# A change to a kernel

A Trainium2 kernel in raw Bass. Each change is traced through the code before it is run; then its result is given, and at the end why.

## The inputs

From the reference program:

~~~python
D_MODEL = 1024
BATCH = 1
SEQ = 512
DEPTH = 2
N_MIXERS = 2
N_MLA_LAYERS = (DEPTH + N_MIXERS - 1) // N_MIXERS
N_RNN_LAYERS = DEPTH // N_MIXERS
N_HEADS = 16
Q_LORA = 384
KV_LORA = 256
QK_NOPE = 64
QK_ROPE = 32
QK_HEAD = QK_NOPE + QK_ROPE
V_HEAD = 64
ROPE_THETA = 10000.0
Q_BLOCK = 128
D_RNN = D_MODEL
RNN_BLOCKS = 4
RNN_BW = D_RNN // RNN_BLOCKS
CONV_W = 4
LRU_C = 8.0
N_EXPERTS = 32
N_GROUPS = 8
EXPERTS_PER_GROUP = N_EXPERTS // N_GROUPS
TOP_K = 2
D_EXPERT = 512
MOE_BLOCK = 128
EPS = 1e-6
kernel_name = "hybrid_mla_rglru_grouped_moe_adaln"
~~~

The reference program's inputs, by name, type and shape:

~~~text
x: float32 [1, 512, 1024]
c: float32 [1, 1024]
positions: int32 [1, 512]
norm_mix: float32 [2, 1024]
norm_ffn: float32 [2, 1024]
w_ada: float32 [2, 1024, 6144]
b_ada: float32 [2, 6144]
mla_w_in: float32 [1, 1024, 672]
mla_q_a_norm: float32 [1, 384]
mla_kv_a_norm: float32 [1, 256]
mla_w_q_b: float32 [1, 384, 1536]
mla_w_kv_b: float32 [1, 256, 2048]
mla_q_norm: float32 [1, 96]
mla_k_norm: float32 [1, 96]
mla_w_o: float32 [1, 1024, 1024]
rnn_w_in: float32 [1, 1024, 2048]
rnn_conv_w: float32 [1, 4, 1024]
rnn_conv_b: float32 [1, 1024]
rnn_lam_f: float32 [1, 1024]
rnn_w_rf: float32 [1, 4, 256, 256]
rnn_b_rf: float32 [1, 1024]
rnn_w_if: float32 [1, 4, 256, 256]
rnn_b_if: float32 [1, 1024]
rnn_lam_b: float32 [1, 1024]
rnn_w_rb: float32 [1, 4, 256, 256]
rnn_b_rb: float32 [1, 1024]
rnn_w_ib: float32 [1, 4, 256, 256]
rnn_b_ib: float32 [1, 1024]
rnn_w_o: float32 [1, 1024, 1024]
w_router: float32 [1024, 32]
router_bias: float32 [32]
moe_w_gu: float32 [2, 32, 1024, 1024]
moe_w_dn: float32 [2, 32, 512, 1024]
~~~

## The kernel

This version passes the check below. Parts that the changes do not touch are left out, as marked.

~~~python
from contextlib import ExitStack
import numpy as np
import concourse.bass as bass
from concourse import mybir
P = 128
F32 = mybir.dt.float32
I32 = mybir.dt.int32
ALU = mybir.AluOpType
ACT = mybir.ActivationFunctionType
AX = mybir.AxisListType
D = 1024
SEQ = 512
KT = D // P
TT = SEQ // P
HALF = 512
# ... lines 16 to 37 left out
ROWS = 32
TILES = P // ROWS
QD = D // TILES
# ... lines 41 to 43 left out
FIXED = 4
CAP = [2, 2, 2, 2, 5, 4, 3, 3, 3] + [2] * (HEAVY - TRIPLE) + [1] * (NE - HEAVY)
FAR_STEP = 8
OVCOL = 85
NCOL = OVCOL + MAX_EXTRA
def column(o, j):
    return o + NE * min(j, 2) + FAR_STEP * max(j - 2, 0)
RUN = ([0, 1, 2, 3, 20, 9, 21, 8, 22, 10, 23, 7, 24, 11, 25, 5, 26, 12, 27, 4, 6]
       + list(range(13, HEAVY)) + [28, 29, 30, 31])
BLOCKS = [(o, j) for o in RUN for j in range(CAP[o])]
NB = len(BLOCKS)
NU = NB // TILES
assert sorted(RUN) == list(range(NE)) and NB == NU * TILES == sum(CAP)
assert max(column(o, j) for o, j in BLOCKS) < OVCOL
# ... lines 58 to 62 left out
PLACE = {_o: _n for _n, _o in enumerate(ORDER)}
RING = 3
IN_SLOT = [len(range(_s, NE, RING)) for _s in range(RING)]
# ... lines 66 to 78 stand in the diff
assert MORE_PLACE % RING == 0 and LAST[ORDER[MORE_PLACE]] <= MORE_BLOCK < BLOCKS.index((ORDER[MORE_PLACE + RING], 0))
VROW = {}
# ... lines 81 to 88 left out
STAGES = {}
OWNER = []
BANK = []
def _stage(name, owners, banks=None):
    STAGES[name] = len(OWNER)
    for n, owner in enumerate(owners):
        BANK.append(len(OWNER) % 8 if banks is None else banks[n])
        OWNER.append(owner)
# ... lines 97 to 106 left out
            _stage(f"tile{l}_{n - 4}", "AD", [2 * (n - 4), 2 * (n - 4) + 1])
# ... lines 108 to 122 left out
_stage("kv", "A" * 16, [0, 1, 2, 3, 4, 5, 6, 7, 2, 3, 4, 5, 6, 7, 6, 7])
_stage("gate0", "DDDD", [2, 3, 4, 5])
# ... lines 125 to 134 stand in the diff
for _b in range(NBLK):
    _stage(f"gate_r{_b}", "AA")
    if _b < NBLK - 1:
        _stage(f"xb{_b + 1}", "DD")
# ... lines 139 to 148 stand in the diff
def evacuated(g):
    who = OWNER[g]
    return who, sum(1 for o in OWNER[:g + 1] if o == who)
def trunk(nc, x, c, positions, norm_mix, norm_ffn, w_ada, b_ada, mla_w_in, mla_q_a_norm, mla_kv_a_norm,
# ... lines 153 to 156 left out
    with ctx:
        def sb(name, shape, dt=F32):
            return ctx.enter_context(nc.sbuf_tensor(name, shape, dt))
        def sem(name):
            return ctx.enter_context(nc.semaphore(name))
        ps = ctx.enter_context(nc.psum_tensor("ps", [P, 8, HALF], F32))
# ... lines 163 to 168 left out
        arena = sb("arena", [P, 18944])
        x_tok = sb("x_tok", [P, TT, D])
        gate_bc = sb("gate_bc", [P, 2, D])
        ident = sb("ident", [P, P])
        ones = sb("ones", [P, P])
        before = sb("before", [P, P])
# ... lines 175 to 186 left out
        scale_col = sb("scale_col", [P, 4, KT])
        shift_col = sb("shift_col", [P, 4, KT])
        ss = sb("ss", [P, TT])
        std = sb("std", [P, TT])
        rstd = sb("rstd", [P, TT])
# ... lines 192 to 197 left out
        up_e = sb("up_e", [P, TT, NE])
# ... lines 199 to 204 stand in the diff
        rs_small = sb("rs_small", [P, 6, TT])
        wtab = sb("wtab", [P, NCOL])
        tok_idx = sb("tok_idx", [P, NCOL], I32)
        order_i = sb("order_i", [P, 1], I32)
        idx_in = sb("idx_in", [P, 1], I32)
# ... lines 210 to 213 left out
        xn_dram = nc.dram_tensor("xn_dram", [SEQ, D], F32)
        cond_dram = nc.dram_tensor("cond_dram", [2 * 6, HALF], F32)
        xn_dram, cond_dram = xn_dram.ap(), cond_dram.ap()
        def view(t, off, *dims):
            n = 1
            for d in dims:
                n *= d
            v = t[:, off:off + n]
            if len(dims) == 2:
                v = v.rearrange("p (a b) -> p a b", a=dims[0])
            elif len(dims) == 3:
                v = v.rearrange("p (a b c) -> p a b c", a=dims[0], b=dims[1])
            assert len(dims) < 4
            return v
# ... lines 228 to 297 left out
        rt = [view(arena, 12800, TT, NE), view(arena, 12928, TT, NE), view(mla_small, 0, TT, NE),
# ... lines 299 to 305 stand in the diff
        ahead = view(arena, 15360, NE, NE)
# ... lines 307 to 313 left out
        slot_i = mla_small[:, 2 * NCOL:3 * NCOL].bitcast(I32)
# ... lines 315 to 317 left out
        acc1_first, acc1_next, acc1_last = view(ring_gu0, 0, 3 * D), view(ring_gu0, 6144, 2 * D), view(arena, 11264, D)
# ... lines 319 to 334 stand in the diff
        S = {}
        for name in (
# ... lines 337 to 340 left out
                "w_o_in", "angle_ready", "trig_ready", "lat_stat", "lat_scaled", "sq_ready", "sq_used", "qk_var",
                "qk_std", "rope_done", "qkn_ready", "qkT_made", "qT_ready", "kT_ready", "s_ready", "nmax_ready",
# ... lines 343 to 349 stand in the diff
                "y_ready", "lam_abs", "lam_exp"):
            S[name] = ctx.enter_context(nc.semaphore(name))
        OV = [{n: ctx.enter_context(nc.semaphore(f"more{l}_{n}")) for n in (
# ... lines 353 to 355 left out
        def bank(g):
            return ps[:, BANK[g], :]
        def chunk(u, k):
            return slice(k, D, KT) if u else slice(k * P, (k + 1) * P)
        def counts(value):
            return not (isinstance(value, int) and value <= 0)
        def emptied(g):
            who, n = evacuated(g)
            return S["a_free" if who == "A" else "d_free"], n
        def last_of(name, count):
# ... lines 366 to 373 stand in the diff
                n[0] += 1
                ins.then_inc(S[name], 1)
                eng.wait_ge(S[name], n[0])
# ... lines 377 to 385 left out
        GU = [view(ring_gu1, 0, KT, D), view(ring_gu0, 0, KT, D), view(arena, 0, KT, D)]
# ... lines 387 to 395 left out
        def landed(place, l):
            return (place // RING + 1 + IN_SLOT[place % RING] * l) * 16
        def gu_landed(place, l):
# ... lines 399 to 408 stand in the diff
            return moe_w_gu[l, e].rearrange("(p k) n -> p (k n)", k=KT)
# ... lines 410 to 412 left out
        def _(sp):
            def load_ada(n):
                ch, hf = divmod(n, 2)
# ... lines 416 to 537 left out
        def _(pool):
# ... lines 539 to 554 left out
            iota(row_id[:, :], [[0, TILES], [1, ROWS]], 0, 0)
# ... lines 556 to 561 stand in the diff
                then(g.memset(inv_freq[:, n:n + 1], float(np.float32(10000.0 ** (-n / RH)))))
# ... lines 563 to 590 left out
            for l in range(2):
# ... lines 592 to 600 left out
                        pool.sem_inc(S["gelu_ready"], 1)
# ... lines 602 to 635 stand in the diff
            pe.wait_ge(S["pool_const"], 1)
# ... lines 637 to 639 left out
            tr(bank(g)[:, 0:NVROW], vrows[:, :], ident[0:NVROW, 0:NVROW]).then_inc(S["unit"], 1)
# ... lines 641 to 697 left out
                    tile_logits(l, TT - 2).then_inc(S["unit"], 1)
                    tile_transposed(l, TT - 1)
                    fold_logits(l, 0, range(TT - 1))
                    tile_logits(l, TT - 1).then_inc(S["unit"], 1)
# ... lines 702 to 883 left out
            for l in range(2):
# ... lines 885 to 944 left out
                mm(later, before[:, :], chosen[:, 1:TT, :], start=True, stop=False)
# ... lines 946 to 974 stand in the diff
# ... lines 975 to 981 left out
# ... lines 982 to 996 stand in the diff
                        for s_ in range(TILES):
                            last = mm(ps[s_ * ROWS:(s_ + 1) * ROWS, pb, 0:2 * QF].rearrange("p (a b) -> p a b", a=2),
                                      rows[:, k, :], pair[:, :, s_, :], start=(k == 0), stop=(k == KT - 1))
                    return last
# ... lines 1001 to 1006 left out
                def block_down(n):
                    o, j = BLOCKS[n]
                    place = PLACE[o]
# ... lines 1010 to 1019 stand in the diff
                        for q in range(TILES):
                            part = slice(q * ROWS, (q + 1) * ROWS)
# ... lines 1022 to 1038 left out
                def more_blocks():
                    o = OV[l]
                    pe.wait_ge(S["more_ready"], l + 1)
                    n_more = pe.value_load(more_i[0:1, 31:32], min_val=0, max_val=MAX_EXTRA)
# ... lines 1043 to 1055 stand in the diff
                                for half in range(2):
                                    for i in (2 * half, 2 * half + 1):
                                        last = to_tokens(4, i % 2, i, [(more_hot, more_yo)])
                                    last.then_inc(o["combined"], 1)
                                    pe.wait_ge(o["added"], u * 2 + half + 1)
                    pe.sem_inc(S["more_pe"], 1)
                pe.sem_inc(OV[l]["dn_done"], 1)
# ... lines 1063 to 1069 stand in the diff
                        pe.wait_ge(S["combine_added"], 4 * NPAIR * l + 2 * (n - TILES))
# ... lines 1071 to 1100 stand in the diff
                        combine(p, half)
# ... lines 1102 to 1113 left out
        def _(act):
# ... lines 1115 to 1274 left out
            for l in range(2):
# ... lines 1276 to 1328 left out
                    for part, g in mine(f"tile{l}_{i}", 2, "A"):
# ... lines 1330 to 1350 left out
                if l == 0:
# ... lines 1352 to 1354 left out
                    act.wait_ge(S["a_free"], evacuated(STAGES["cond1"] + 2)[1])
                    by_tile = cond_dram.rearrange("(n s) c -> s n c", s=TILES)
                    for s_ in range(TILES):
                        act.dma_start(by_tile[s_:s_ + 1], cond_rows[s_ * ROWS:s_ * ROWS + 1, :, :]
# ... lines 1359 to 1381 stand in the diff
                    act.dma_start(shift_col[:, 3, :], chunk_of(3).rearrange("(p k) -> p k", k=KT)).then_inc(S["cond_in"], 16)
                    act.dma_start(scale_col[:, 3, :], chunk_of(4).rearrange("(p k) -> p k", k=KT)).then_inc(S["cond_in"], 16)
                    act.dma_start(gate_bc[:, 0, :], chunk_of(2).partition_broadcast(P)).then_inc(S["cond_in"], 16)
# ... lines 1385 to 1391 left out
                def more_blocks():
                    o = OV[l]
                    act.wait_ge(S["more_ready"], l + 1)
                    act.wait_ge(S["dn_done"], base + MORE_BLOCK + 1)
                    n_more = act.value_load(more_i[0:1, 31:32], min_val=0, max_val=MAX_EXTRA)
                    with act.Fori(0, 2) as group:
                        with act.If(n_more > group * GROUP):
# ... lines 1399 to 1405 stand in the diff
                                A(hsil[:, 0, :], ps[:, 2, 0:QF], ACT.Silu).then_inc(o["sil"], 1)
# ... lines 1407 to 1424 stand in the diff
            v = nc.vector
            def ada_half(n):
                ch, hf = divmod(n, 2)
# ... lines 1428 to 1431 left out
                for k in range(4):
                    w = ada_buf(n)[:, k, :]
                    ck = c_act[:, 4 * hf + k:4 * hf + k + 1]
                    if hf == 0 and k == 0:
                        ins = v.tensor_scalar(acc, w, ck, None, ALU.mult)
# ... lines 1437 to 1470 left out
                v.tensor_copy(dst[:, :], bank(g)[:, 0:width]).then_inc(S["d_free"], 1)
# ... lines 1472 to 1504 left out
                v.tensor_copy(lat[:, i, HALF:LAT], bank(g)[:, 0:LAT - HALF]).then_inc(S["d_free"], 1)
# ... lines 1506 to 1611 left out
                    v.tensor_copy(gate_bc[:, 0, n * HALF:(n + 1) * HALF], bank(g)).then_inc(S["d_free"], 1)
# ... lines 1613 to 1707 left out
                (_, g), = mine(f"tile{l}_{i}", 2, "D")
                dve.wait_ge(S["unit"], g + 1)
                v.tensor_copy(xT[:, i % 2, HALF:2 * HALF], bank(g)).then_inc(S["d_free"], 1)
# ... lines 1711 to 1723 left out
                v.tensor_copy(lgT[:, (TT - 1) * P:SEQ], bank(g)[:, (TT - 1) * P:SEQ]).then_inc(S["d_free"], 1)
# ... lines 1725 to 1745 left out
            for l in range(2):
                if l == 1:
# ... lines 1748 to 1764 left out
                            v.tensor_copy(xb_pad[:, m, 2:2 + SEQ], bank(g)).then_inc(S["d_free"], 1)
# ... lines 1766 to 1781 left out
                    for b in range(NBLK):
# ... lines 1783 to 1798 left out
                        for dr in range(2):
# ... lines 1800 to 1806 left out
                            for m in range(2):
                                n = 2 * dr + m
                                rev = slice(None, None, -1) if dr else slice(None)
                                ins = v.tensor_tensor_scan(rc_s[:, n, rev], r_s[:, n, rev], i_s[:, n, rev], 0.0,
# ... lines 1811 to 1821 left out
# ... lines 1822 to 1835 stand in the diff
                    dve.wait_ge(S["dn_done"], base + n + 1)
                    v.scalar_tensor_tensor(out=yo[:, n % 4, :], in0=ps[:, dn_bank(n), 0:QD], scalar=wtab[:, col:col + 1],
                                           in1=gate_bc[:, 1, l * QD:(l + 1) * QD], op0=ALU.mult, op1=ALU.mult
                                           ).then_inc(S["yo_ready"], 1)
                def hmid_out(n):
                    dve.wait_ge(S["sil_ready"], base + n + 1)
                    v.tensor_tensor(hmid[:, n % 2, :], hsil[:, n % 2, :], ps[:, gu_bank(n), QF:2 * QF], ALU.mult
                                    ).then_inc(S["hmid_ready"], 1)
                    if base + n >= 2:
                        dve.wait_ge(S["dn_done"], base + n - 1)
                    dve.wait_ge(S["hmid_ready"], base + n + 1)
                    v.transpose(hmidT[:, n % 2, :], hmid[:, n % 2, :].rearrange("p (f k) -> p k f", k=FT)
                                ).then_inc(S["hmidT_ready"], 1)
# ... lines 1849 to 1886 left out
# ... lines 1887 to 1899 stand in the diff
                                            op0=ALU.mult, op1=ALU.add))
                v.tensor_copy(cnt, bank(g)[:, 0:NE]).then_inc(S["d_free"], 1)
# ... lines 1902 to 1905 left out
                v.scalar_tensor_tensor(out=flat(row_at), in0=flat(blk), scalar=-float(ROWS),
# ... lines 1907 to 1931 stand in the diff
# ... lines 1932 to 1935 left out
# ... lines 1936 to 1941 stand in the diff
# ... lines 1942 to 1944 left out
# ... lines 1945 to 1950 stand in the diff
                row8, col8, sc8, wt8, den = (pick8[:, n, :] for n in range(5))
                then(v.tensor_tensor(sel, both, by_choice(row_at), ALU.mult))
# ... lines 1953 to 1959 stand in the diff
                then(v.reciprocal(den[:, 0:TT], den[:, 0:TT]))
                for k in range(2):
                    ins = v.tensor_tensor(wt8[:, k * TT:(k + 1) * TT], sc8[:, k * TT:(k + 1) * TT], den[:, 0:TT], ALU.mult)
                then(ins)
                def hots(ns):
                    for n in ns:
                        v.tensor_scalar(hot_row[:, n, :], row_id[:, :], row8[:, n:n + 1], None, ALU.is_equal)
                        v.tensor_scalar(hot_col[:, n, 0:NCOL], col_id[:, 0:NCOL], col8[:, n:n + 1], val[:, n:n + 1],
                                        ALU.is_equal, ALU.mult)
# ... lines 1969 to 1978 stand in the diff
                v.tensor_copy(wtab[:, :], bank(gs_)[:, NCOL:2 * NCOL])
                then(v.tensor_scalar(empty, bank(gs_)[:, 0:NCOL], 0.0, float(SKIP), ALU.is_equal, ALU.mult))
                v.scalar_tensor_tensor(out=slot, in0=bank(gs_)[:, 0:NCOL], scalar=-1.0, in1=empty, op0=ALU.add,
# ... lines 1982 to 1990 stand in the diff
# ... lines 1991 to 1997 left out
                    v.tensor_copy(more_i[:, 31:32], cum[0:1, NE - 1:NE]).then_inc(S["more_ready"], 1)
# ... lines 1999 to 2004 left out
                def more_blocks():
                    o = OV[l]
                    dve.wait_ge(S["more_ready"], l + 1)
                    n_more = dve.value_load(more_i[0:1, 31:32], min_val=0, max_val=MAX_EXTRA)
# ... lines 2009 to 2014 stand in the diff
                                dve.wait_ge(o["hmid"], ub + 1)
                                v.transpose(hmidT[:, 0, :], hmid[:, 0, :].rearrange("p (f k) -> p k f", k=FT)
                                            ).then_inc(o["hmidT"], 1)
                                dve.wait_ge(o["dn_done"], ub + 2)
# ... lines 2019 to 2034 left out
                        tile_added(4, i % 2, i).then_inc(S["combine_added"], 1)
                def tokens_hot(n):
                    c_ = column(*BLOCKS[n])
                    v.tensor_scalar(tok_hot[n % 4], col_id[:, :], tok_f[:, c_:c_ + 1], None, ALU.is_equal
                                    ).then_inc(S["tok_hot_ready"], 1)
                for n in range(NB):
                    if n == MORE_BLOCK + 1:
                        down_out(n - 1)
# ... lines 2043 to 2055 stand in the diff
                        added(NPAIR - 2, 1)
# ... lines 2057 to 2060 left out
                    if n not in (0, TILES, MORE_BLOCK + 1, NB - 1):
# ... lines 2062 to 2071 stand in the diff
                    dve.wait_ge(S["unit"], STAGES[f"last{l}"] + 2 * (i + 1))
                    tile_added(4 * ((i + 1) % 2), 0, i).then_inc(S["combine_added"], 1)
                    dve.wait_ge(S["combine_added"], 4 * NPAIR * l + 4 * (NPAIR - 1) + i + 1)
# ... lines 2075 to 2078 left out
                dve.sem_inc(S["d_free"], 8)
# ... lines 2080 to 2102 left out
~~~

## The check

Each version is built for the chip and then run in the instruction-level simulator with its race detector on. The run must end, and the outputs must be finite and agree with the reference within bounds. A version can fail by a data race, a semaphore race, a deadlock, NaN or inf, wrong values, a read of memory that it has not written, or a refusal by the build. The simulator fills memory that was never written with NaN and refuses most reads of bytes that still belong to an earlier tile.

## Change 1, to the kernel above

~~~diff
--- before.py
+++ after.py
@@ -66,13 +66,13 @@
 LAST = {_o: max(n for n, b in enumerate(BLOCKS) if b[0] == _o) for _o in ORDER}
 NPAIR = NB // 2
 EARLY = TILES
+NPICK = 2 * FIXED
 COMBINED = {n: [((n - TILES) // 2, n % 2)] for n in range(TILES, NB - 4)}
 COMBINED[NB - 4] = [(NPAIR - 4, 0)]
 COMBINED[NB - 3] = [(NPAIR - 4, 1), (NPAIR - 3, 0)]
 COMBINED[NB - 2] = [(NPAIR - 3, 1)]
 MORE_PLACE = 12
 MORE_UNIT = 5
-MORE_SET = MORE_UNIT % 2
 MORE_BLOCK = TILES * MORE_UNIT + TILES - 1
 assert [PLACE[BLOCKS[n][0]] for n in (NB - 2, NB - 1)] == [NE - 2, NE - 1] and (NE - 2) % RING == 0
 assert sum(COMBINED.values(), []) == [(p, h) for p in range(NPAIR - 2) for h in range(2)]
@@ -125,10 +125,7 @@
 _project_and_route(0)
 _stage("cond1", "AAA", [3, 4, 5])
 _stage("rank0", "DD", [6, 7])
-_stage("picks0_0", "AD", [2, 3])
-_stage("picks0_1", "A", [4])
 _stage("slots0", "D", [4])
-_stage("picks0_2", "A", [7])
 _stage("last0", "D" * 8, range(8))
 _stage("norm2", "AD" * 4)
 _stage("xb0", "DD")
@@ -139,10 +136,7 @@
     _stage(f"rg{_b}", "A" * 8)
 _project_and_route(1)
 _stage("rank1", "DD", [6, 7])
-_stage("picks1_0", "AD", [2, 3])
-_stage("picks1_1", "A", [4])
 _stage("slots1", "D", [4])
-_stage("picks1_2", "A", [7])
 _stage("last1", "D" * 8, range(8))
 def before_in_bank(g):
     return max((n for n in range(g) if BANK[n] == BANK[g]), default=-1)
@@ -199,6 +193,7 @@
         down_g = sb("down_g", [P, TT, NG])
         keyadd = sb("keyadd", [P, NE])
         pidx = sb("pidx", [P, 1])
+        pquart = sb("pquart", [P, 1])
         row_id = sb("row_id", [P, P])
         col_id = sb("col_id", [P, SEQ])
         val = sb("val", [P, 2 * TT])
@@ -299,7 +294,6 @@
               view(mla_small, 128, TT, NE), view(arena, 13056, TT, NE), view(arena, 13184, TT, NE),
               view(mla_small, 256, TT, NE), view(mla_small, 384, TT, NE), view(mla_big, 0, TT, NE)]
         picked_hot = [view(arena, 12288, TT, P), view(gate_bc[:, 0, :], HALF, TT, P)]
-        picked_rows = [arena[:, 13312:13312 + D], gate_bc[:, 0, :]]
         chosen = view(arena, 16640, TT, NE)
         chosen_sums = view(arena, 16640, TT, TT * NE)
         keys = view(arena, 16800, TT, FIXED)
@@ -319,16 +313,18 @@
         acc1 = [acc1_first[:, n * D:(n + 1) * D] for n in range(3)] + [acc1_next[:, n * D:(n + 1) * D] for n in range(2)]
         acc1 = acc1 + [acc1_last]
         xn_moe = view(arena, 12288, TT, D)
-        xg = view(arena, 12288, D)
-        xgT = view(arena, 14336, 2, KT, P)
+        xg = view(arena, 12288, 4, QD)
+        xgT = view(arena, 14336, 4, KT, ROWS)
         yo = view(arena, 16384, 4, QD)
         hsil = view(arena, 17408, 2, QF)
         hmid = view(arena, 17664, 2, QF)
         hmidT = view(arena, 17920, 2, P)
         tok_f = view(mla_big, TT * NE, NCOL)
-        tok_hot = [view(arena, 13312, SEQ), view(arena, 13824, SEQ), gate_bc[:, 1, HALF:D], view(arena, 18176, SEQ)]
-        more_yo = view(arena, 18688, QD)
-        more_hot = gate_bc[:, 0, 0:HALF]
+        tok_hot = [view(arena, 13312, SEQ), view(arena, 13824, SEQ), gate_bc[:, 1, HALF:D], view(arena, 15360, SEQ)]
+        more_hot = view(arena, 15872, SEQ)
+        more_yo = view(arena, 18176, QD)
+        more_xg = view(arena, 18432, QD)
+        more_xgT = view(arena, 18688, KT, ROWS)
         lam_c = sb("lam_c", [P, 2, KT])
         lam_m2 = view(lam_t.rearrange("p a b -> p (a b)"), 0, 2, KT)
         first_s = sb("first_s", [P, 4])
@@ -343,7 +339,7 @@
                 "p_ready", "spread_done", "spread_out", "pT_made", "pT_a", "pT_d", "pv_done", "rrec_ready", "o_done", "router_in",
                 "scores_ready", "route_ready", "pre_ready", "picks_ready", "std_ready", "mix_std", "mix_rstd", "mix_a", "mix_d", "cond_saved", "cond_in", "chosen_ready", "order_ready", "hot_ready", "xn_saved0", "xn_saved1", "xn_saved2", "xn_saved3",
                 "slots_ready", "more_ready", "gathered", "tok_hot_ready", "combined", "combine_added",
-                "gu_in0", "gu_in1", "gu_in2", "dn_in0", "dn_in1", "dn_in2", "gu_done", "dn_done", "xT_made",
+                "gu_in0", "gu_in1", "gu_in2", "dn_in0", "dn_in1", "dn_in2", "gu_done", "dn_done", "picked", "rows_turned",
                 "xT_a", "xT_d", "sil_ready", "hmid_ready", "hmidT_ready", "yo_ready", "stage_in0", "stage_in1",
                 "stage_in2", "stage_used", "acc1_zero", "acc1_bias", "out_done",
                 "wx_in", "wg_in", "wr_in", "xc_ready", "gz_ready", "gs_ready", "gelu_ready", "t_ready", "p_ready1", "rc_ready", "st_ready",
@@ -366,8 +362,6 @@
             return {OWNER[g]: g for g in range(STAGES[name], STAGES[name] + count)}.values()
         def mine(name, count, who):
             return [(n, STAGES[name] + n) for n in range(count) if OWNER[STAGES[name] + n] == who]
-        def picked_bank(l, t, hf):
-            return STAGES[f"picks{l}_{t + hf}"] if t else STAGES[f"picks{l}_0"] + hf
         def in_order(eng, name):
             n = [0]
             def then(ins):
@@ -399,10 +393,11 @@
             return landed(place, l) + (16 * (FT + l) if place % RING == RING - 1 else 0)
         def dn_landed(place, l):
             return landed(place, l) + (16 * (FT - 1) if place % RING == 0 else 0)
+        xn_quarters = xn_dram.rearrange("t (s d) -> (t s) d", s=TILES)
         def gu_bank(n):
-            return 5 if n < EARLY and n % 2 else 2
+            return (5 if n < EARLY else 0) if n % 2 else 2
         def dn_bank(n):
-            return 6 if n < EARLY and n % 2 else 3
+            return (6 if n < EARLY else 1) if n % 2 else 3
         def gone(place, l):
             return NB * l + LAST[ORDER[place]] + 1
         def gu_rows(l, e):
@@ -556,6 +551,8 @@
             iota(col_id[:, :], [[1, SEQ]], 0, 0)
             iota(pidx[:, :], [[0, 1]], 0, 1)
             iota(keyadd[:, :], [[-1, NE]], NE - 1, 0)
+            for q in range(TILES):
+                then(g.memset(pquart[q * ROWS:(q + 1) * ROWS, :], float(q)))
             for e in range(FIXED):
                 then(g.memset(keyadd[:, e:e + 1], float(32768 << (FIXED - 1 - e))))
             for n in range(RH):
@@ -602,34 +599,34 @@
                 for i in range(TT):
                     pool.wait_ge(S[f"xn_saved{i}"], 16 * (l + 1))
                 pool.wait_ge(S["slots_ready"], l + 1)
-                def gather(t):
-                    pool.wait_ge(S["xT_made"], NU * l + (1 if t == 2 else t))
-                    for q in range(TILES):
-                        col = column(*BLOCKS[TILES * t + q])
-                        part = slice(q * ROWS, (q + 1) * ROWS)
-                        g.indirect_dma_start(xg[part, :], None, xn_dram,
-                                             bass.IndirectOffsetOnAxis(ap=tok_idx[0:ROWS, col:col + 1], axis=0),
-                                             bounds_check=SEQ - 1, oob_is_err=False).then_inc(S["gathered"], 16)
-                for t in range(2, MORE_UNIT + 2):
-                    gather(t)
+                def gather(n):
+                    col = column(*BLOCKS[n])
+                    if n < NPICK + 4:
+                        pool.wait_ge(S["picked"], NPICK * (l + 1))
+                    else:
+                        pool.wait_ge(S["rows_turned"], NB * l + n - 3)
+                    g.indirect_dma_start(xg[:, n % 4, :], None, xn_quarters,
+                                         bass.IndirectOffsetOnAxis(ap=tok_idx[:, col:col + 1], axis=0),
+                                         bounds_check=TILES * SEQ - 1, oob_is_err=False).then_inc(S["gathered"], 16)
+                for n in range(NPICK, MORE_BLOCK + 1):
+                    gather(n)
                 o = OV[l]
                 pool.wait_ge(S["more_ready"], l + 1)
-                pool.wait_ge(S["xT_made"], NU * l + MORE_UNIT + 2)
                 n_more = pool.value_load(more_i[0:1, 31:32], min_val=0, max_val=MAX_EXTRA)
                 with pool.Fori(0, 2) as group:
                     with pool.If(n_more > group * GROUP):
                         with pool.Fori(group * GROUP, group * (MAX_EXTRA - GROUP) + GROUP) as u:
-                            g.tensor_copy(idx_in[0:ROWS, :], tok_idx[0:ROWS, bass.ds(u + OVCOL, 1)]).then_inc(o["idx"], 1)
+                            g.tensor_copy(idx_in[:, :], tok_idx[:, bass.ds(u + OVCOL, 1)]).then_inc(o["idx"], 1)
                             pool.wait_ge(o["idx"], u + 1)
                             pool.sem_inc(S["pool_step"], 1)
-                            g.indirect_dma_start(xg[0:ROWS, :], None, xn_dram,
-                                                 bass.IndirectOffsetOnAxis(ap=idx_in[0:ROWS, :], axis=0),
-                                                 bounds_check=SEQ - 1, oob_is_err=False).then_inc(o["gathered"], 16)
+                            g.indirect_dma_start(more_xg, None, xn_quarters,
+                                                 bass.IndirectOffsetOnAxis(ap=idx_in[:, :], axis=0),
+                                                 bounds_check=TILES * SEQ - 1, oob_is_err=False).then_inc(o["gathered"], 16)
                             pool.wait_ge(o["gathered"], u * 16 + 16)
                             pool.wait_ge(o["xT_made"], u + 1)
                             pool.sem_inc(S["pool_step"], 1)
-                for t in range(MORE_UNIT + 2, NU):
-                    gather(t)
+                for n in range(MORE_BLOCK + 1, NB):
+                    gather(n)
         @block.tensor
         def _(pe):
             mm, tr = nc.tensor.matmul, nc.tensor.transpose
@@ -946,29 +943,22 @@
                 pe.wait_ge(S["pre_ready"], l + 1)
                 mm(bank(g)[:, 0:NE], ones[:, :], chosen_sums[:, 3, 0:NE], start=True, stop=True).then_inc(S["unit"], 1)
                 mm(later, ones[:, :], chosen_sums[:, 0:TT - 1, 0:NE], start=False, stop=True).then_inc(S["unit"], 1)
-                def pick_rows(t, hf):
-                    g = picked_bank(l, t, hf)
-                    pe.wait_ge(*emptied(before_in_bank(g)))
+                base = NB * l
+                def pick(b):
+                    e, half = divmod(b, 2)
+                    if b >= 2:
+                        pe.wait_ge(S["rows_turned"], base + b - 1)
                     for i in range(TT):
-                        pe.wait_ge(S["picks_ready"], 2 * TT * l + TT * t + i + 1)
-                        last = mm(bank(g), picked_hot[t][:, i, :], x_tok[:, i, hf * HALF:(hf + 1) * HALF],
-                                  start=(i == 0), stop=(i == TT - 1))
-                    last.then_inc(S["unit"], 1)
-                def picks_transposed(t):
-                    for hf in range(2):
-                        pe.wait_ge(*emptied(picked_bank(l, t, hf)))
-                    if t:
-                        pe.wait_ge(S["xT_a"], NU * l + t)
-                        pe.wait_ge(S["xT_d"], NU * l + t)
-                    for k in range(KT):
-                        last = tr(ps[:, k // 4, (k % 4) * P:(k % 4 + 1) * P], picked_rows[t][:, chunk(1, k)], ident[:, :])
-                    last.then_inc(S["xT_made"], 1)
-                for hf in range(2):
-                    pick_rows(0, hf)
+                        pe.wait_ge(S["picks_ready"], TT * (FIXED * l + e) + i + 1)
+                        hot = picked_hot[e // 2][:, i, (e % 2 * 2 + half) * ROWS:(e % 2 * 2 + half + 1) * ROWS]
+                        for s_ in range(TILES):
+                            last = mm(ps[s_ * ROWS:(s_ + 1) * ROWS, b % 2, 0:QD], hot, x_tok[:, i, s_ * QD:(s_ + 1) * QD],
+                                      start=(i == 0), stop=(i == TT - 1))
+                    last.then_inc(S["picked"], 1)
                 for n in range(2):
                     pe.wait_ge(*emptied(STAGES[f"logits{l}_{n}"]))
-                picks_transposed(0)
-                pick_rows(1, 0)
+                pick(0)
+                pick(1)
                 def slots_products():
                     g = STAGES[f"slots{l}"]
                     pe.wait_ge(*emptied(before_in_bank(g)))
@@ -982,15 +972,6 @@
                 if l == 0:
                     for last_unit in last_of("cond1", 3):
                         pe.wait_ge(*emptied(last_unit))
-                base = NB * l
-                def rows_transposed(t):
-                    pe.wait_ge(S["gathered"], ((NU - 2) * l + t - 1) * 16 * TILES)
-                    pe.wait_ge(S["xT_a"], NU * l + t)
-                    pe.wait_ge(S["xT_d"], NU * l + t)
-                    for k in range(KT):
-                        last = tr(ps[:, k // 4, (k % 4) * P:(k % 4 + 1) * P], xg[:, chunk(1, k)],
-                                  ident[:, :])
-                    last.then_inc(S["xT_made"], 1)
                 def gate_up(pb, rows, w, ks):
                     for k in ks:
                         pair = w[:, k, :].rearrange("p (two s f) -> p two s f", two=2, s=TILES)
@@ -1010,10 +991,10 @@
                     pe.wait_ge(S["hmidT_ready"], base + n + 1)
                     if j == 0:
                         pe.wait_ge(S[f"dn_in{place % RING}"], dn_landed(place, l))
-                    if n >= EARLY:
-                        pe.wait_ge(S["yo_ready"], base + n)
-                    elif base + n >= 2:
+                    if base + n >= 2:
                         pe.wait_ge(S["yo_ready"], base + n - 1)
+                    if n == TILES + 1:
+                        pe.wait_ge(S["rows_turned"], base + NPICK)
                     down(dn_bank(n), hmidT[:, n % 2, :], DN[place % RING]).then_inc(S["dn_done"], 1)
                 def to_tokens(bank0, cols, i, blocks):
                     for b, (hot, rows) in enumerate(blocks):
@@ -1043,13 +1024,9 @@
                     with pe.Fori(0, 2) as group:
                         with pe.If(n_more > group * GROUP):
                             with pe.Fori(group * GROUP, group * (MAX_EXTRA - GROUP) + GROUP) as u:
-                                pe.wait_ge(o["gathered"], u * 16 + 16)
-                                for k in range(KT):
-                                    last = tr(ps[:, k // 4, (k % 4) * P:(k % 4 + 1) * P], xg[:, chunk(1, k)], ident[:, :])
-                                last.then_inc(o["xT_made"], 1)
                                 pe.wait_ge(o["xT_ready"], u + 1)
                                 pe.wait_ge(o["w_in"], u * 32 + 32)
-                                gate_up(2, xgT[:, MORE_SET, :, 0:ROWS], GU[0], range(KT)).then_inc(o["gu_done"], 1)
+                                gate_up(2, more_xgT, GU[0], range(KT)).then_inc(o["gu_done"], 1)
                                 pe.wait_ge(o["hmidT"], u + 1)
                                 down(3, hmidT[:, 0, :], DN[0]).then_inc(o["dn_done"], 1)
                                 pe.wait_ge(o["yo"], u + 1)
@@ -1063,7 +1040,6 @@
                 for n in range(NB):
                     if n == TILES:
                         block_down(n - 1)
-                        picks_transposed(1)
                     if n == MORE_BLOCK + 1:
                         block_down(n - 1)
                         pe.wait_ge(S["yo_ready"], base + n)
@@ -1071,30 +1047,27 @@
                         more_blocks()
                     o, j = BLOCKS[n]
                     place = PLACE[o]
-                    t, q = divmod(n, TILES)
-                    if q == 0:
-                        pe.wait_ge(S["xT_a"], NU * l + t + 1)
-                        pe.wait_ge(S["xT_d"], NU * l + t + 1)
+                    if n in (1, 2, 3):
+                        pick(n + 1)
+                    pe.wait_ge(S["xT_a"], base + n + 1)
+                    if n < 2:
+                        pe.wait_ge(S["xT_d"], 2 * l + n + 1)
                     if n == NB - 1:
                         combine(NPAIR - 2, 0)
                         block_down(n - 1)
                         combine(NPAIR - 2, 1)
                     if j == 0:
                         pe.wait_ge(S[f"gu_in{place % RING}"], gu_landed(place, l))
-                    if n >= EARLY:
-                        pe.wait_ge(S["hmid_ready"], base + n)
-                    elif base + n >= 2:
+                    if base + n >= 2:
                         pe.wait_ge(S["hmid_ready"], base + n - 1)
-                    mine_rows = xgT[:, t % 2, :, q * ROWS:(q + 1) * ROWS]
-                    gate_up(gu_bank(n), mine_rows, GU[place % RING], range(KT // 2))
-                    if q == TILES - 2 and t and t + 1 < NU:
-                        rows_transposed(t + 1)
-                    gate_up(gu_bank(n), mine_rows, GU[place % RING], range(KT // 2, KT)).then_inc(S["gu_done"], 1)
+                    if n == TILES + 1:
+                        pe.wait_ge(S["rows_turned"], base + NPICK - 1)
+                    gate_up(gu_bank(n), xgT[:, n % 4, :, :], GU[place % RING], range(KT)).then_inc(S["gu_done"], 1)
                     if n == TILES - 1:
+                        for b in range(TILES + 1, NPICK):
+                            pick(b)
                         slots_products()
-                        pick_rows(1, 1)
                     if n == TILES:
-                        pe.wait_ge(*emptied(picked_bank(l, 1, 1)))
                         pe.wait_ge(*emptied(STAGES[f"slots{l}"]))
                         pe.wait_ge(S["yo_ready"], base + TILES)
                     for p, half in COMBINED.get(n, []):
@@ -1359,23 +1332,14 @@
                                       ).then_inc(S["cond_saved"], 16)
                 base = NB * l
                 u = 2 * l + 1
-                def rows_out(t):
-                    act.wait_ge(S["xT_made"], NU * l + t + 1)
-                    if t >= 2:
-                        act.wait_ge(S["gu_done"], base + TILES * (t - 1))
-                    for k in range(4):
-                        last = A(xgT[:, t % 2, k, :], ps[:, 0, k * P:(k + 1) * P], ACT.Identity,
+                def rows_scaled(n):
+                    act.wait_ge(S["rows_turned"], base + n + 1)
+                    for k in range(KT // 2 if n < 2 else KT):
+                        last = A(xgT[:, n % 4, k, :], xgT[:, n % 4, k, :], ACT.Identity,
                                  scale=scale_col[:, u, k:k + 1], bias=shift_col[:, u, k:k + 1])
                     last.then_inc(S["xT_a"], 1)
-                def picks_out(t, hf):
-                    g = picked_bank(l, t, hf)
-                    act.wait_ge(S["unit"], g + 1)
-                    A(picked_rows[t][:, hf * HALF:(hf + 1) * HALF], bank(g), ACT.Copy).then_inc(S["a_free"], 1)
-                act.wait_ge(S["xn_saved1"], 16 * (l + 1))
-                picks_out(0, 0)
-                act.wait_ge(S["xn_saved2"], 16 * (l + 1))
-                rows_out(0)
-                picks_out(1, 0)
+                rows_scaled(0)
+                rows_scaled(1)
                 def conditioning_in():
                     act.wait_ge(S["cond_saved"], 16 * TILES)
                     chunk_of = lambda ch: cond_dram[2 * ch:2 * ch + 2, :].rearrange("h c -> (h c)")
@@ -1399,7 +1363,7 @@
                             with act.Fori(group * GROUP, group * (MAX_EXTRA - GROUP) + GROUP) as ub:
                                 act.wait_ge(o["xT_made"], ub + 1)
                                 for k in range(KT):
-                                    last = A(xgT[:, MORE_SET, k, :], ps[:, k // 4, (k % 4) * P:(k % 4 + 1) * P], ACT.Identity,
+                                    last = A(more_xgT[:, k, :], more_xgT[:, k, :], ACT.Identity,
                                              scale=scale_col[:, u, k:k + 1], bias=shift_col[:, u, k:k + 1])
                                 last.then_inc(o["xT_ready"], 1)
                                 act.wait_ge(o["gu_done"], ub + 1)
@@ -1407,18 +1371,14 @@
                 for n in range(NB):
                     if n == MORE_BLOCK + 1:
                         more_blocks()
-                    if n == TILES:
-                        picks_out(1, 1)
-                        rows_out(1)
                     if l == 0 and n == MORE_BLOCK + TILES:
-                        act.wait_ge(S["more_pe"], 1)
                         conditioning_in()
-                    if n % TILES == TILES - 1 and n >= TILES and n // TILES + 1 < NU:
-                        rows_out(n // TILES + 1)
                     act.wait_ge(S["gu_done"], base + n + 1)
                     if base + n >= 2:
                         act.wait_ge(S["hmid_ready"], base + n - 1)
                     A(hsil[:, n % 2, :], ps[:, gu_bank(n), 0:QF], ACT.Silu).then_inc(S["sil_ready"], 1)
+                    if n + 2 < NB:
+                        rows_scaled(n + 2)
         @block.vector
         def _(dve):
             then = in_order(dve, "dve_order")
@@ -1822,14 +1782,22 @@
                 logits_out(l)
                 base = NB * l
                 u = 2 * l + 1
-                def rows_out(t):
-                    dve.wait_ge(S["xT_made"], NU * l + t + 1)
-                    if t >= 2:
-                        dve.wait_ge(S["gu_done"], base + TILES * (t - 1))
-                    for k in range(4, KT):
-                        last = v.tensor_scalar(xgT[:, t % 2, k, :], ps[:, 1, (k - 4) * P:(k - 3) * P],
-                                               scale_col[:, u, k:k + 1], shift_col[:, u, k:k + 1],
-                                               ALU.mult, ALU.add)
+                def rows_turned(n):
+                    if n >= 4:
+                        dve.wait_ge(S["gu_done"], base + n - 3)
+                    if n < NPICK:
+                        dve.wait_ge(S["picked"], NPICK * l + n + 1)
+                        src = ps[:, n % 2, 0:QD]
+                    else:
+                        dve.wait_ge(S["gathered"], 16 * ((NB - NPICK) * l + n - NPICK + 1))
+                        src = xg[:, n % 4, :]
+                    v.transpose(xgT[:, n % 4, :, :].rearrange("p k r -> p (k r)"), src.rearrange("p (c k) -> p k c", k=KT)
+                                ).then_inc(S["rows_turned"], 1)
+                def rows_half_scaled(n):
+                    dve.wait_ge(S["rows_turned"], base + n + 1)
+                    for k in range(KT // 2, KT):
+                        last = v.tensor_scalar(xgT[:, n % 4, k, :], xgT[:, n % 4, k, :], scale_col[:, u, k:k + 1],
+                                               shift_col[:, u, k:k + 1], ALU.mult, ALU.add)
                     last.then_inc(S["xT_d"], 1)
                 def down_out(n):
                     col = column(*BLOCKS[n])
@@ -1887,13 +1855,11 @@
                 ranks = bank(g + 1)[:, 0:TT * NE].rearrange("p (i e) -> p i e", i=TT)
                 then(v.scalar_tensor_tensor(out=keys, in0=ranks[:, :, 0:FIXED], scalar=1.0, in1=chosen[:, :, 0:FIXED],
                                             op0=ALU.add, op1=ALU.mult))
-                def picks_hot(t):
+                def picks_hot(e):
                     for i in range(TT):
-                        for e in range(2):
-                            ins = v.tensor_scalar(picked_hot[t][:, i, e * 2 * ROWS:(e + 1) * 2 * ROWS],
-                                                  col_id[:, 1:2 * ROWS + 1], keys[:, i, 2 * t + e:2 * t + e + 1],
-                                                  rstd[:, i:i + 1], ALU.is_equal, ALU.mult)
-                        ins.then_inc(S["picks_ready"], 1)
+                        v.tensor_scalar(picked_hot[e // 2][:, i, e % 2 * 2 * ROWS:(e % 2 + 1) * 2 * ROWS],
+                                        col_id[:, 1:2 * ROWS + 1], keys[:, i, e:e + 1], rstd[:, i:i + 1],
+                                        ALU.is_equal, ALU.mult).then_inc(S["picks_ready"], 1)
                 picks_hot(0)
                 key, cnt, order, ncap, nblk, nov, cum, ovb, one_row = (ex[:, n, :] for n in range(9))
                 then(v.scalar_tensor_tensor(out=key, in0=bank(g)[:, 0:NE], scalar=float(NE), in1=keyadd[:, :],
@@ -1907,25 +1873,29 @@
                                        in1=bank(g + 1)[:, 0:TT * NE], op0=ALU.mult, op1=ALU.add
                                        ).then_inc(S["d_free"], 1)
                 dve.wait_ge(S["d_free"], evacuated(g + 1)[1])
+                dve.wait_ge(S["xn_saved2"], 16 * (l + 1))
+                rows_turned(0)
+                rows_half_scaled(0)
                 picks_hot(1)
+                rows_turned(1)
+                rows_half_scaled(1)
                 dve.wait_ge(S["xn_saved3"], 16 * (l + 1))
                 then(v.tensor_tensor(ahead, key.rearrange("p (o e) -> p o e", o=1).to_broadcast([P, NE, NE]),
                                      key.rearrange("p (e o) -> p e o", o=1).to_broadcast([P, NE, NE]), ALU.is_gt))
                 then(v.tensor_reduce(order, ahead, AX.X, ALU.add))
-                dve.wait_ge(S["xn_saved1"], 16 * (l + 1))
-                g = STAGES[f"picks{l}_0"] + 1
-                dve.wait_ge(S["unit"], g + 1)
-                v.tensor_copy(picked_rows[0][:, HALF:2 * HALF], bank(g)).then_inc(S["d_free"], 1)
                 then(v.scalar_tensor_tensor(out=ord_f[0:NE, 0:NE], in0=order[0:NE, :], scalar=pidx[0:NE, :],
                                             in1=up_e[0:NE, 0, :], op0=ALU.is_equal, op1=ALU.mult))
                 then(v.tensor_reduce(ord_f[0:NE, NE:NE + 1], ord_f[0:NE, 0:NE], AX.X, ALU.add))
                 v.tensor_copy(order_i[0:NE, :], ord_f[0:NE, NE:NE + 1]).then_inc(S["order_ready"], 1)
+                hmid_out(0)
+                rows_turned(2)
+                picks_hot(2)
                 then(v.tensor_scalar(ncap, order, float(HEAVY), None, ALU.is_lt))
                 for rank, when in ((TRIPLE, ALU.is_lt), (FIXED, ALU.is_ge), (FIXED, ALU.is_equal), (FIXED, ALU.is_equal),
                                    (FIXED + 1, ALU.is_equal)):
                     then(v.scalar_tensor_tensor(out=ncap, in0=order, scalar=float(rank), in1=ncap, op0=when, op1=ALU.add))
-                dve.wait_ge(S["xn_saved2"], 16 * (l + 1))
-                rows_out(0)
+                hmid_out(1)
+                rows_turned(3)
                 then(v.tensor_scalar(nblk, cnt, 1.0 / ROWS, (ROWS - 1.0) / (2 * ROWS), ALU.mult, ALU.add))
                 then(v.tensor_scalar(nblk, nblk, ROUNDER, None, ALU.add))
                 then(v.scalar_tensor_tensor(out=nov, in0=nblk, scalar=-ROUNDER, in1=ncap, op0=ALU.add,
@@ -1936,6 +1906,7 @@
                 then(v.scalar_tensor_tensor(out=ovb, in0=cum, scalar=float(OVCOL), in1=nov, op0=ALU.add,
                                             op1=ALU.subtract))
                 then(v.tensor_tensor(ovb, ovb, ncap, ALU.subtract))
+                picks_hot(3)
                 per_token = lambda t: t.rearrange("p (o e) -> p o e", o=1).to_broadcast([P, TT, NE])
                 then(v.scalar_tensor_tensor(out=col_at, in0=blk, scalar=float(NE), in1=per_token(order),
                                             op0=ALU.mult, op1=ALU.add))
@@ -1945,6 +1916,8 @@
                 then(v.tensor_tensor(col_ov, blk, per_token(ovb), ALU.add))
                 then(v.tensor_tensor(over, blk, per_token(ncap), ALU.is_ge))
                 then(v.copy_predicated(flat(col_at), flat(over).bitcast(I32), flat(col_ov)))
+                hmid_out(2)
+                rows_turned(4)
                 both = arena[:, 12800:12800 + 2 * TT * NE].rearrange("p (k x) -> p k x", k=2)
                 by_choice = lambda t: flat(t).rearrange("p (o x) -> p o x", o=1).to_broadcast([P, 2, TT * NE])
                 sel8 = sel.rearrange("p k (i e) -> p (k i) e", e=NE)
@@ -1953,7 +1926,8 @@
                 then(v.tensor_reduce(row8, sel8, AX.X, ALU.add))
                 then(v.tensor_tensor(sel, both, by_choice(col_at), ALU.mult))
                 then(v.tensor_reduce(col8, sel8, AX.X, ALU.add))
-                hmid_out(0)
+                hmid_out(3)
+                rows_turned(5)
                 then(v.tensor_tensor(sel, both, by_choice(scores), ALU.mult))
                 then(v.tensor_reduce(sc8, sel8, AX.X, ALU.add))
                 then(v.tensor_tensor(den[:, 0:TT], sc8[:, 0:TT], sc8[:, TT:2 * TT], ALU.add))
@@ -1969,10 +1943,9 @@
                         v.tensor_scalar(hot_col[:, n, NCOL:2 * NCOL], col_id[:, 0:NCOL], col8[:, n:n + 1], wt8[:, n:n + 1],
                                         ALU.is_equal, ALU.mult).then_inc(S["hot_ready"], 1)
                 hots(range(TT))
-                hmid_out(1)
+                rows_turned(6)
                 hots(range(TT, 2 * TT))
-                hmid_out(2)
-                hmid_out(3)
+                rows_turned(7)
                 gs_ = STAGES[f"slots{l}"]
                 empty, slot = slot_f[:, 0, :], slot_f[:, 1, :]
                 dve.wait_ge(S["unit"], gs_ + 1)
@@ -1982,9 +1955,9 @@
                                        op1=ALU.add).then_inc(S["d_free"], 1)
                 dve.wait_ge(S["d_free"], evacuated(gs_)[1])
                 then(v.tensor_copy(slot_i, slot))
-                v.tensor_scalar(tok_idx[:, :], slot_i, 1, None, ALU.logical_shift_right).then_inc(S["slots_ready"], 1)
-                dve.wait_ge(S["slots_ready"], l + 1)
-                then(v.tensor_copy(tok_f, tok_idx[:, :]))
+                then(v.tensor_scalar(slot_i, slot_i, 1, None, ALU.logical_shift_right))
+                then(v.tensor_copy(tok_f, slot_i))
+                v.tensor_scalar(tok_idx[:, :], tok_f, float(TILES), pquart[:, :], ALU.mult, ALU.add).then_inc(S["slots_ready"], 1)
                 def more_set():
                     for half in range(2):
                         part = slice(half * HALF_EXTRA, (half + 1) * HALF_EXTRA)
@@ -2009,6 +1982,9 @@
                     with dve.Fori(0, 2) as group:
                         with dve.If(n_more > group * GROUP):
                             with dve.Fori(group * GROUP, group * (MAX_EXTRA - GROUP) + GROUP) as ub:
+                                dve.wait_ge(o["gathered"], ub * 16 + 16)
+                                v.transpose(more_xgT.rearrange("p k r -> p (k r)"), more_xg.rearrange("p (c k) -> p k c", k=KT)
+                                            ).then_inc(o["xT_made"], 1)
                                 dve.wait_ge(o["sil"], ub + 1)
                                 v.tensor_tensor(hmid[:, 0, :], hsil[:, 0, :], ps[:, 2, QF:2 * QF], ALU.mult
                                                 ).then_inc(o["hmid"], 1)
@@ -2043,13 +2019,10 @@
                         more_blocks()
                     if n == TILES:
                         down_out(n - 1)
-                        rows_out(1)
                         for early in range(TILES - 1):
                             tokens_hot(early)
                     if l == 0 and n == 2 * MORE_BLOCK:
                         conditioning_set()
-                    if n % TILES == TILES - 1 and n >= TILES and n // TILES + 1 < NU:
-                        rows_out(n // TILES + 1)
                     if n == NB - 1:
                         added(NPAIR - 2, 0)
                         down_out(n - 1)
@@ -2062,10 +2035,11 @@
                         down_out(n - 1)
                     if n == TILES + 1:
                         more_set()
-                        dve.wait_ge(S["more_ready"], l + 1)
                         tokens_hot(n - 2)
                     if n > TILES:
                         tokens_hot(n - 1)
+                    if NPICK <= n + 3 < NB and n > TILES:
+                        rows_turned(n + 3)
                 tokens_hot(NB - 1)
                 down_out(NB - 1)
                 for i in range(TT):
~~~

### Trace

1. The hunks, in order.
- Constants: `NPICK = 8` is added and `MORE_SET` removed. The `picks*` stages leave banks 2, 3, 4 and 7.
- Buffers: `pquart` is new. `picked_rows` goes. `xg` becomes four slots at arena 12288–13312 and `xgT` four slots at 14336–15360. `tok_hot[3]` moves to 15360, `more_hot` to 15872, `more_yo` to 18176, `more_xg` to 18432 and `more_xgT` to 18688–18944.
- Semaphores: `xT_made` becomes `picked` and `rows_turned`.
- Banks: odd blocks from n=4 on use banks 0 and 1.
- Pool: one indirect DMA per block instead of four per unit.
- PE: `pick(b)` into banks 0/1, with no TensorE transposes of rows.
- ACT: `rows_scaled(n)` in place. The `xn_saved1`, `xn_saved2` and `more_pe` waits go.
- DVE: `rows_turned(n)`, `rows_half_scaled`, indices multiplied by four plus quarter, and `xn_saved1` is no longer waited for.

2. Is the layout right? The transpose reads `"p (c k) -> p k c"` with k=8, so partition 32q+c, chunk k, column r holds quarter q of row r at element 8c+k. That is feature 256q+8c+k = 8p+k. `gu_rows` uses `(p k)`, and so does the printed load of `scale_col`. The layout agrees.

3. Do the gather indices agree? `xn_quarters` has 2048 rows, and row 4t+q is quarter q of token t. `pquart` holds q on partitions 32q to 32q+31. `row_id` is `[[0, TILES],[1, ROWS]]`, so all four quadrants carry the same 32 slots. `tok_f` is taken before the multiply, so the token one-hots keep plain tokens. An empty slot previously had to lie at or beyond 512; times four it lies at or beyond 2048, and is skipped.

4. Can the early picks deadlock? PE issues pick 0 and 1, then gate 0. At n=1, `pick(2)` needs `rows_turned >= base+1`, which DVE gives before `hmid_out(0)`. `rows_turned(2)` needs `picked` 3, given by that pick. At n=2, `pick(3)` needs base+2. At n=3, `pick(4)` needs base+3 and the hots of e=2, which precede `hmid_out(1)`. Picks 5, 6 and 7 need base+4, +5 and +6. DVE reaches turn 4 after `hmid_out(2)`, turn 5 after `hmid_out(3)`, and 6 and 7 around the hots, with `gu_done` at most base+4. ACT scales row n+2 after Silu n. No cycle appears in the printed lines. The usual `block_down(n-1)` call is left out.

5. Are PSUM banks reused safely? `pick(b)` waits for turn b-2, the last reader of its bank. Gate 5 enters bank 0 only after `rows_turned >= base+7`, so turn 6 is done. Down 5 enters bank 1 after base+8. Gate 7 waits `hmid_ready >= base+6`, meaning block 5 was read. Down 7 waits `yo_ready >= base+6`. Each pick uses four quadrants with `start` at i=0, and the Trainium skill's PSUM page makes the clearing per bank and quadrant, so the four groups do not erase one another.

6. Is `xgT` overwritten early? Turn n waits `gu_done >= base+n-3`, which covers gate n-4. For n=8 this is gate 4, and slot 0 is free.

7. Does dropping `xn_saved1` expose anything? `xn_moe` tile 1 occupies 13312–14336, and `tok_hot[0]` and `tok_hot[1]` are written there from n=4. DVE now waits on `xn_saved2` and `xn_saved3`, and no longer on `xn_saved1`. Pool waits on all four, but its first effect seen by DVE is `gathered` at n=5. The issuing lines are left out, so another path may exist. This stays an open data-race suspicion.

8. Do four row gathers on `gathered` satisfy the individual waits? Take l=0. Pool runs `gather(8)`, `gather(9)`, `gather(10)`, `gather(11)`. Each has `n < NPICK + 4`, so each waits only `picked >= 8`, already true. Nothing separates the four DMAs, and all do `.then_inc(S["gathered"], 16)`.

9. The consumer of block 8 is `dve.wait_ge(S["gathered"], 16 * (... + n - NPICK + 1))`, which is 16. With four in flight, the first 16 increments can be some of block 8's and some of block 9's. The Trainium skill's page on DMA says exactly this of two in-flight DMAs sharing one semaphore: each engine posts its own +1, and an intermediate total does not show which DMA landed. Waits for 32 and 48 have the same fault.

10. Does a later wait limit it? `gather(12)` waits `rows_turned >= 9`, itself reached through the ambiguous 16, while 9, 10 and 11 may still be in flight. So a middle trip keeps several outstanding too. The removed code waited `((NU-2)*l + t-1) * 16 * TILES`: at t=2 that is 64, the full total of four gathers. The next unit's gather came after `xT_made`, so no partial sum was ever tested. The change turns a whole-batch wait into partial waits. The one Pool queue does not repair it, since issue order is not completion order.

11. Overflow path: `more_xg` is gathered once per u, `o["gathered"]` is waited at u*16+16 by Pool, and `xT_made` before the next gather. Those waits are unambiguous. Skipped rows of `more_xg` keep old bytes at 18432–18688, whose earlier writers are left out; nothing can be settled there. `conditioning_in` writes `gate_bc[:, 0]` long after pick 7, and `more_hot` has left it, so losing `more_pe` is covered.

12. Weighing: the shared `gathered` count is present on every schedule, from the first gathered block of layer 0. The `xn_saved1` gap would come slightly earlier, but depends on unseen lines and on whether that save can still be outstanding after tiles 2 and 3. The kernel elsewhere gives in-flight transfers separate semaphores (`xn_saved0` to `xn_saved3`, `gu_in0` to `gu_in2`), which fits a checker that refuses partial waits. The forecast is a semaphore race on `gathered`.

Verdict before the run: it fails with a semaphore race (chance of passing: 12 in 100).

### Result

The version failed with a semaphore race.

~~~text
SemaphoreRace: DVE (I-16630) waits for semaphore $180 gathered >= 16, which can be met by Pool (I-1848) (incremented it to 16) and also by Pool (I-1860) (incremented it to 64): on hardware the wait may pass after either.
~~~

## Trying a fix

Steps 8 to 10 found it: DVE I-16630 awaits `gathered` $180 >= 16 for block 8, while Pool I-1848 reaches 16 and I-1860 reaches 64, with blocks 8 to 11 in flight together. Each gather must follow its predecessor's completion; this needs no new semaphore.

~~~diff
--- before.py
+++ after.py
@@ -606,4 +606,6 @@
                     else:
                         pool.wait_ge(S["rows_turned"], NB * l + n - 3)
+                    if n > NPICK:
+                        pool.wait_ge(S["gathered"], 16 * ((NB - NPICK) * l + n - NPICK))
                     g.indirect_dma_start(xg[:, n % 4, :], None, xn_quarters,
                                          bass.IndirectOffsetOnAxis(ap=tok_idx[:, col:col + 1], axis=0),
~~~

Pool now waits for the full count of the previous block before issuing, so every later increment follows those that a DVE wait counts. Block 8 of layer 1 is covered through `picked`, which follows DVE's last waits of layer 0. Pool waits only on transfers already issued, so no cycle arises. The four slots stay. The main risk is a hidden second fault, such as step 7's open `xn_saved1` gap or old bytes in `more_xg`. Chance of passing: 66 in 100.

The patched version passed the check.

The run confirms that the order between gathers removes the refusal; the patched version was not run on a chip. The patch cures the fault but adds more order than needed: it gives up every overlap between gathers, though the four slots stay. "Each gather must follow its predecessor's completion" is stricter than the rule: it holds only while all the gathers share one semaphore and each block has its own wait on it. By the code, a semaphore per slot, changed in the name list, the increment and DVE's wait, would also do, since a slot is gathered again only after DVE has waited for its last gather.

## Why change 1 failed

The rule is that an increment that a wait does not count must be ordered after that wait or after the increments it counts. The message reports a breach of it, and the Trainium skill's DMA page gives the ground: DMAs in flight together can fill one another's count. The old kernel met it by waiting for a unit's whole total, and it gathered unit 3 only after `xT_made`. A chip could be harmed: the page reports stale partitions from this pattern on trn2, though this kernel was not run there.

The trace in hindsight. Steps 8 and 9 decided it, and they hold. Step 10 correctly found what protected the old kernel.

Step 7's doubt about `xn_saved1` applies to the patched version too, which restores no such wait. The checker found no race there, so for the checker it is settled; for a chip it is not. Steps 3, 4, 7 and 11 lean partly on left-out lines (the value of `SKIP`, the `block_down` call, the issue of the saves, earlier writers of `more_xg`). Step 12's inference from the kernel's other semaphores was a guess about the checker.

To carry over. When a wait for a whole batch of DMAs is split into a wait per DMA, count how many can be in flight on that semaphore; if more than one, a partial total does not show that the transfer waited for has landed.
